# A change to a kernel

A Trainium2 kernel in Tile. Each change is traced through the code before it is run; then its result is given, and at the end why.

## The inputs

From the reference program:

~~~python
D_MODEL = 1024
BATCH = 1
SEQ = 256
DEPTH = 1
GRID_W = 64
CTX_LEN = 256
HEAD_DIM = 64
EPS = 1e-6
ATTN_HEADS = 8
ATTN_KV_HEADS = 2
ATTN_GROUP = ATTN_HEADS // ATTN_KV_HEADS
ATTN_WIDTH = ATTN_HEADS * HEAD_DIM
ATTN_KV_WIDTH = ATTN_KV_HEADS * HEAD_DIM
Q_BLOCK = 128
ROPE_THETA = 10000.0
HYENA_WIDTH = 256
HYENA_ORDER = 2
HYENA_SHORT = 3
HYENA_BANDS = 16
HYENA_POS_DIM = 1 + 2 * HYENA_BANDS
HYENA_FILTER_HIDDEN = 64
HYENA_DECAY_TARGET = 1e-2
HYENA_FAST_DECAY = 0.3
HYENA_SLOW_DECAY = 1.5
RWKV_HEADS = 4
RWKV_WIDTH = RWKV_HEADS * HEAD_DIM
RWKV_DECAY_RANK = 64
RWKV_ICLR_RANK = 64
RWKV_GATE_RANK = 128
RWKV_GN_EPS = 64e-5
RWKV_SPLITS = (RWKV_WIDTH, RWKV_WIDTH, RWKV_WIDTH, 2 * RWKV_DECAY_RANK, 2 * RWKV_ICLR_RANK, RWKV_GATE_RANK)
RWKV_PROJ = 3 * RWKV_WIDTH + 2 * RWKV_DECAY_RANK + 2 * RWKV_ICLR_RANK + RWKV_GATE_RANK
LRU_WIDTH = 256
LRU_BLOCKS = 4
LRU_BLOCK = LRU_WIDTH // LRU_BLOCKS
LRU_CONV = 4
LRU_C = 8.0
N_BRANCH = 4
N_GROUPS = 4
~~~

## The kernel

This version passes the check below. Parts that the changes do not touch are left out, as marked.

~~~python
import math
from contextlib import ExitStack
import numpy as np
import concourse.bass as bass
import concourse.tile as tile
from concourse import mybir
from concourse._compat import with_exitstack
F32 = mybir.dt.float32
F32R = mybir.dt.float32r
I32 = mybir.dt.int32
AF = mybir.ActivationFunctionType
ALU = mybir.AluOpType
AX = mybir.AxisListType
PSUM = bass.MemoryType.PSUM
D = 1024
S = 256
EPS = 1e-6
NE = 16
NSTAT = 2
RANK = [(3, 0, 128), (4, 0, 128), (2, 0, 96), (0, 0, 64), (0, 64, 64), (5, 0, 64), (5, 64, 64), (6, 0, 64),
        (6, 64, 64), (2, 96, 32), (1, 0, 32), (1, 32, 32), (1, 64, 32), (1, 96, 32)]
NGRP = NSTAT + 1 + max(g for g, _, _ in RANK)
assert len(RANK) == NE - NSTAT
_PV = {}
def _pv_layout():
    off = 0
    for name, n in (
        ("c", 8), ("cc", 8), ("ada_b", 48), ("q_norm", 1), ("k_norm", 1),
        ("hcw", 18), ("hcb", 6), ("fb1", 1), ("fb2", 1), ("skip", 4),
        ("mu", 18), ("w0", 4), ("a0", 4), ("k_k", 2), ("k_a", 2), ("r_k", 2),
        ("ln_w", 2), ("ln_b", 2), ("lcw", 8), ("lcb", 2), ("lba", 4), ("lbx", 4), ("lam", 4),
    ):
        _PV[name] = (off, n)
        off += n
    return off
_NPV = _pv_layout()
def _cols(v):
    return np.ascontiguousarray(v.reshape(-1, 128).T)
def _pack_params(i):
    z = np.zeros(64, np.float32)
    parts = [
        _cols(i["c"]), _cols(i["c_ctx"]), _cols(_by_partition(i["ada_b"])),
        _cols(np.concatenate([i["q_norm"].ravel()] * 2)), _cols(np.concatenate([i["k_norm"].ravel()] * 2)),
        _cols(i["hy_conv_w"]), _cols(i["hy_conv_b"]),
        _cols(np.concatenate([z, i["hy_fb1"].ravel()])), _cols(np.concatenate([i["hy_fb2"].ravel(), z])),
        _cols(i["hy_skip"]), _cols(i["rw_mu"]), _cols(i["rw_w0"]), _cols(i["rw_a0"]),
        _cols(i["rw_k_k"]), _cols(i["rw_k_a"]), _cols(i["rw_r_k"]), _cols(i["rw_ln_w"]), _cols(i["rw_ln_b"]),
        _cols(i["lru_conv_w"]), _cols(i["lru_conv_b"]), _cols(i["lru_ba"]), _cols(i["lru_bx"]), _cols(i["lru_lambda"]),
    ]
    return np.ascontiguousarray(np.concatenate(parts, axis=1), dtype=np.float32)
_CN = {}
_CN_OFF = [0]
def _consts():
    outs = ([], [], [])
    def add(name, a, g=0):
        a = np.asarray(a, np.float32)
        if a.shape[0] < 128:
            a = np.concatenate([a, np.zeros((128 - a.shape[0],) + a.shape[1:], np.float32)])
        a = a.reshape(128, -1)
        _CN[name] = (sum(b.shape[1] for b in outs[g]), a.shape[1])
        outs[g].append(a)
    def add2(name, a):
        add(name, a, 1)
    def add3(name, a):
        add(name, a, 2)
    p = np.arange(128)
    add("ident", np.eye(128))
    add("blk", (p[:, None] // 64 == p[None, :] // 64))
    add("blk2", (p[:, None] // 64 == np.arange(2)[None]))
    t32 = np.arange(256, dtype=np.float32) / np.float32(256)
    bands = np.arange(1, 17, dtype=np.float32)
    ang = (np.float32(2.0 * math.pi) * t32)[:, None] * bands
    feat = np.concatenate([t32[:, None], np.sin(ang.astype(np.float64)), np.cos(ang.astype(np.float64))], 1)
    global _FEAT
    _FEAT = np.ascontiguousarray(feat.T, dtype=np.float32)
    fr = (10000.0 ** (-np.arange(16, dtype=np.float32) / np.float32(16))).astype(np.float32)
    pos = np.stack([np.arange(256) // 64, np.arange(256) % 64], -1).astype(np.float32)
    ra = (pos[..., None] * fr).astype(np.float64)
    cs = np.cos(ra)
    sn = np.sin(ra)
    cT = np.zeros((64, 256))
    sT = np.zeros((64, 256))
    rot = np.zeros((64, 64))
    for d in range(64):
        a, h, f = d // 32, (d // 16) % 2, d % 16
        cT[d] = cs[:, a, f]
        sT[d] = -sn[:, a, f] if h == 0 else sn[:, a, f]
        rot[d + 16 if h == 0 else d - 16, d] = 1.0
    add2("rope", np.concatenate([np.concatenate([cT, sT], 1)] * 2))
    add("rot", np.block([[rot, np.zeros((64, 64))], [np.zeros((64, 64)), rot]]))
    t = np.arange(256)[:, None].astype(np.float64)
# ... lines 92 to 94 left out
    nyq = (-1.0) ** np.arange(256)
    imn = im.copy()
    imn[:, 0] = nyq
    fwd = np.concatenate([re, imn], 1).reshape(2, 128, 512).transpose(1, 0, 2)
    add2("dft", fwd)
    dl = np.linspace(-math.log(1e-2) / 1.5, -math.log(1e-2) / 0.3, 256, dtype=np.float32)
    dec = np.exp((-t32[:, None] * dl).astype(np.float64))
    add2("hydec", dec.reshape(2, 128, 256).transpose(1, 0, 2))
    ir = 2 * re.T / 512
    ir[0] = 1.0 / 512
    ii = 2 * im.T / 512
    ii[0] = nyq / 512
    add2("idft", np.concatenate([ir, ii], 0).reshape(4, 128, 256).transpose(1, 0, 2))
    s64 = p % 64
    tt = np.arange(64)
    st0, st1 = s64[:, None] < tt, s64[:, None] > tt
    lo = p[:, None] < 64
    add("mask0", np.concatenate([st0, st0], 1))
    add("mask1", np.concatenate([np.where(lo, st1, st0), np.where(lo, st0, st1)], 1))
    add("late1", st1[:, :32])
    add("inc0", s64[:, None] <= tt)
    add("inc1", s64[:, None] >= tt)
    add("half", np.concatenate([s64[:, None] < 32, s64[:, None] >= 32], 1))
    rm = np.ones((128, 512))
    rm[:, ::64] = 0
    add("rm", rm)
    add3("tri", p[:, None] < p[None, :])
    row = lambda v: np.broadcast_to(np.asarray(v, np.float32).ravel(), (128, np.size(v)))
    add3("iota", row(np.arange(256)))
    add3("iota1", row(np.arange(1, 129)))
    i4 = np.arange(4)
    add3("tie", row(np.where(i4[None, :] < i4[:, None], -1.2e-38, 0.0)))
    nd = len(RANK)
    add3("rev", row(nd - 1 - np.arange(nd)))
    add3("eid", row(NSTAT + np.arange(nd)))
    add3("gpbase", row(256 * np.arange((NGRP + 1) // 2)))
    add3("sbase", row(128 * np.arange(NSTAT)))
    add3("scap", row([128] * NSTAT))
    add3("rbase", row([128 * (NSTAT + g) + o for g, o, n in RANK]))
    add3("rcap", row([n for g, o, n in RANK]))
    return [np.ascontiguousarray(np.concatenate(o, 1), dtype=np.float32) for o in outs]
_CONST, _CONSTH, _CONSTL = _consts()
T_Q, T_K, T_V, T_HY, T_R, T_RK, T_RV, T_W1, T_A1, T_G1, T_LG, T_LX, T_GT = (
    0, 4, 5, 6, 12, 14, 16, 18, 19, 20, 21, 23, 25)
def _tile_w_in(w):
    w = w.reshape(D, 7296)
    q = w[:, :512].reshape(D, 2, 4, 64).transpose(0, 2, 1, 3).reshape(D, 512)
    w = np.concatenate([q, w[:, 512:]], 1)
    return np.ascontiguousarray(w.reshape(8, 128, 57, 128).transpose(2, 1, 0, 3).reshape(57, 128, 1024))
def _by_partition(w):
    w = w.reshape(-1, 6, D).copy()
    for v in (3, 4):
        w[:, v] = w[:, v].reshape(-1, 128, 8).transpose(0, 2, 1).reshape(-1, D)
    return w.reshape(-1, 6 * D)
def _tile_ada(w):
    w = _by_partition(w.reshape(D, 6 * D))
    return np.ascontiguousarray(w.reshape(8, 128, 12, 512).transpose(2, 1, 0, 3).reshape(12, 128, 4096))
def _blockdiag(i):
    out = np.zeros((128, 2, 2, 2, 128), np.float32)
    for a, name in enumerate(("lru_wa", "lru_wx")):
        w = i[name].reshape(2, 4, 64, 64)
        for d in range(2):
            for n in range(4):
                h = n % 2
                out[h * 64:h * 64 + 64, a, d, n // 2, h * 64:h * 64 + 64] = w[d, n]
    return out.reshape(128, 1024)
def _attn_rows(w):
    return np.ascontiguousarray(w.reshape(2, 4, 64, D).transpose(1, 0, 2, 3).reshape(512, D))
def _filter_pack(i):
    out = np.zeros((128, 1024), np.float32)
    out[:64] = i["hy_f3"].reshape(64, 1024)
    out[64:97, :256] = _FEAT
    out[64:97, 256:320] = i["hy_f1"].reshape(33, 64)
    out[64:128, 320:384] = i["hy_f2"].reshape(64, 64)
    return out
def prepare(i):
    i = {k: np.asarray(v) for k, v in i.items()}
    return {
        "x": i["x"].reshape(S, D), "ctx": i["ctx"].reshape(S, D),
        "ada": _tile_ada(i["ada_w"]), "w_in": _tile_w_in(i["w_in"]),
        "pv": _pack_params(i), "cst": _CONST, "csth": _CONSTH, "cstl": _CONSTL,
        "hfp": _filter_pack(i),
        "rwa": np.concatenate([i["rw_w2"].reshape(128, 256), i["rw_a2"].reshape(128, 256)], 1),
        "rg2": i["rw_g2"].reshape(128, 256),
        "lbd": _blockdiag(i),
        "wb": np.concatenate([_attn_rows(i["w_br_attn"])] + [i[k].reshape(256, D) for k in
                             ("w_br_hyena", "w_br_rwkv", "w_br_lru")], 0),
        "w_out": i["w_out"].reshape(D, D),
        "wr": np.concatenate([i["moe_w_grp"].reshape(D, 4), i["moe_w_rt"].reshape(D, NE)], 1),
        "br": np.concatenate([i["moe_b_grp"].reshape(1, 4), i["moe_b_rt"].reshape(1, NE)], 1),
        "w1": i["moe_w1"].reshape(NE, D, 512), "w3": i["moe_w3"].reshape(NE, D, 512),
        "w2": i["moe_w2"].reshape(NE, 512, D),
    }
class _Slots:
    def __init__(self, tc):
        self.tc = tc
        self.tag_of = {}
        self.last = {}
    def tile(self, pool, shape, dt, name, tag=None, bufs=1):
        tag = tag or name
        t = pool.tile(shape, dt, name=name, tag=tag, bufs=bufs)
        self.tag_of[t.tensor.name] = (pool.name, tag)
        return t
    def note(self, o, ins):
        n = getattr(getattr(o, "tensor", None), "name", None)
        key = self.tag_of.pop(n, None)
        if key is None:
            return
        if key in self.last:
            self.tc.add_manual_dep(ins.ins, self.last[key].ins.name, mybir.DependencyInfo(
                mybir.DependencyClass.NoSync, mybir.DependencyReason.SCHED_ONLY), reason="slots in order")
        self.last[key] = ins
class _Eng:
    def __init__(self, eng, slots):
        self._e, self._s = eng, slots
    def __getattr__(self, n):
        f = getattr(self._e, n)
        def g(*a, **k):
            r = f(*a, **k)
            self._s.note(k["out"] if "out" in k else a[0], r)
            if k.get("accum_out") is not None:
                self._s.note(k["accum_out"], r)
            return r
        return g
def body(ctx, tc, I, out, dbg=None, upto=None):
    nc = tc.nc
    def after(ins, other):
        tc.add_manual_dep(ins.ins, other.ins.name, mybir.DependencyInfo(
            mybir.DependencyClass.NoSync, mybir.DependencyReason.SCHED_ONLY), reason="loads in order")
    P = 128
    dbg = dbg or {}
    slots = _Slots(tc)
    V, A, G, T, SP = (_Eng(e, slots) for e in (nc.vector, nc.scalar, nc.gpsimd, nc.tensor, nc.sync))
    mul, add, sub = ALU.mult, ALU.add, ALU.subtract
    def tap(name, ap):
        if name in dbg:
            nc.sync.dma_start(dbg[name], ap)
    def pool(name, stack, side="left", space=None):
        k = {"space": space} if space else {"side": side}
        return stack.enter_context(tc.tile_pool(name=name, bufs=1, **k))
# ... lines 235 to 237 left out
    hx = pool("tokens", slate)
    mq = pool("late", slate)
    gp_ = pool("big", ctx, side="right")
    yp = pool("branches", sw, side="right")
# ... lines 242 to 246 left out
    RAW, HI = 3, 3
    MA, MB = 12, 14
    B2, B4, O2, O4 = 9, 7, 7, 2
    def alloc(pool_, shape, tag, bufs, dt=F32):
        def f(name, dt=dt):
            return slots.tile(pool_, [P] + shape, dt, name, tag, bufs)
        return f
    b2, b4, b8 = alloc(mp, [512], "b2", B2), alloc(mq, [32, 32], "b4", B4), alloc(gp_, [2048], "b8", 2)
    o2, o4 = alloc(mp, [512], "o2", O2), alloc(mp, [1024], "o4", O4)
    pj_, mm_, mo_ = alloc(ps, [512], "pj", 2), alloc(ps, [512], "mm", 3), alloc(ps, [512], "mo", 3)
    def pj():
        return pj_("pj")
    def mm():
        return mm_("mm")
    def mo():
        return mo_("mo")
    def act(o, i, f=AF.Copy, **k):
        A.activation(out=o, in_=i, func=f, **k)
    def stt(o, a, s, b, op0=mul, op1=add, eng=V):
        return eng.scalar_tensor_tensor(out=o, in0=a, scalar=s, in1=b, op0=op0, op1=op1)
    def ts(o, a, s1, s2=None, op0=mul, op1=add, eng=V):
        if s2 is None:
            eng.tensor_scalar(out=o, in0=a, scalar1=s1, scalar2=None, op0=op0)
        else:
            eng.tensor_scalar(out=o, in0=a, scalar1=s1, scalar2=s2, op0=op0, op1=op1)
    def tt(o, a, b, op=mul, eng=V):
        eng.tensor_tensor(out=o, in0=a, in1=b, op=op)
    def cpy(o, i):
        return V.tensor_copy(out=o, in_=i)
    def red(o, i, op=add):
        return V.tensor_reduce(out=o, in_=i, axis=AX.X, op=op)
    def mmul(o, l, r, start=True, stop=True, shared=False):
        T.matmul(out=o, lhsT=l, rhs=r, start=start, stop=stop, skip_group_check=shared)
    def small(name, shape, bufs=1, p_=cw, dt=F32):
        return slots.tile(p_, [P] + shape, dt, name, name, bufs)
    NCA = 258
    pv = small("pv", [_NPV])
    SP.dma_start(pv, I["pv"])
    ident = small("ident", [128], 1, cp)
    SP.dma_start(ident, I["cst"][:, :128])
    cst = small("cst", [_CONST.shape[1] - 128])
    SP.dma_start(cst[:, :NCA - 128], I["cst"][:, 128:NCA])
    hfp, dft = (b4(q).rearrange("p a b -> p (a b)") for q in ("hfp", "dft"))
    hdh = o4("hdh")
    hdec, hh = hdh[:, :512], hdh[:, 512:]
    SP.dma_start(hfp, I["hfp"])
    SP.dma_start(hdec, I["csth"][:, _CN["hydec"][0]:_CN["hydec"][0] + 512])
    SP.dma_start(dft, I["csth"][:, _CN["dft"][0]:_CN["dft"][0] + 1024])
    xin = slots.tile(gp_, [P, 4, D], F32, "xin", "b16", 1)
    SP.dma_start(xin[:, 0:2], I["ctx"].rearrange("(a p) d -> p a d", p=P))
    SP.dma_start(xin[:, 2:4], I["x"].rearrange("(a p) d -> p a d", p=P))
    def pc(name):
        o, n = _PV[name]
        return pv[:, o:o + n]
    def cn(name):
        o, n = _CN[name]
        return cst[:, o - 128:o - 128 + n]
    def ch_(name):
        o, n = _CN[name]
        return I["csth"][:, o:o + n]
    def tr(o, i):
        T.transpose(out=o, in_=i, identity=ident[:i.shape[0], :i.shape[0]])
    def rsqrt(y, x, tag="", p_=cw):
        t = small("rsq" + tag, [16], 1, p_)[:, :x.free_size()]
        V.tensor_scalar(out=t.bitcast(I32), in0=x.bitcast(I32), scalar1=1, scalar2=None, op0=ALU.arith_shift_right)
        ts(y.bitcast(I32), t.bitcast(I32), -1.0, float(0x5f3759df))
        for _ in range(3):
            stt(t, y, -0.5, y, mul, mul)
            tt(t, t, x)
            stt(y, t, 1.5, y, add, mul)
    def head_rsqrt(sqs, scale, eps, n, psa, big, tag):
        na = n // 128
        nt = len(sqs)
        pn = psa()
        for i, sq in enumerate(sqs):
            for a in range(na):
                c = (i * na + a) * 2
                mmul(pn[:, c:c + 2], sq[:, a * 128:(a + 1) * 128], cn("blk2"))
        k = 2 * nt * na
        x, y = small("hrx" + tag, [16])[:, :k], small("hry" + tag, [16])[:, :k]
        ts(x, pn[:, :k], scale, eps)
        rsqrt(y, x, tag)
        yb = big("hrb")
        if len(yb.shape) == 3:
            yb = yb.rearrange("p a b -> p (a b)")
        yb = yb.rearrange("p (k h d) -> p k h d", h=2, d=64)[:, :k // 2]
        cpy(yb, y.rearrange("p (a h) -> p a h", h=2).unsqueeze(3).to_broadcast([P, k // 2, 2, 64]))
        r = []
        for i in range(nt):
            pb = psa()
            for a in range(na):
                mmul(pb[:, a * 128:(a + 1) * 128], yb[:, i * na + a].rearrange("p h d -> p (h d)"), ident)
            r.append(pb[:, :n])
        return r
    ones = small("ones", [128], 1, cp)
    V.memset(ones, 1.0)
    sT = small("sT", [8, 32])
    V.memset(sT, 0.0)
    th = small("th", [16])
    act(th, pv[:, 0:16], AF.Tanh, scale=0.5)
    ts(th, th, 0.5, 0.5)
    tt(sT[:, :, 0:2], pv[:, 0:16].rearrange("p (v j) -> p j v", v=2), th.rearrange("p (v j) -> p j v", v=2))
    adaT = small("adaT", [48, 2])
    def rawt():
        return slots.tile(wr_, [P, 1024], F32, "raw", "raw", RAW)
    ada_loads = []
    def ada_block(b, psa):
        pa = psa()
        for q in range(4):
            w = b4("adaw").rearrange("p a b -> p (a b)")
            ada_loads.append(SP.dma_start(w, I["ada"][b, :, q * 1024:(q + 1) * 1024]))
            for jj in range(2):
                j = 2 * q + jj
                for g in range(4):
                    mmul(pa[32 * g:32 * g + 32, :128], sT[:, j, :],
                         w[:, jj * 512 + g * 128:jj * 512 + g * 128 + 128], j == 0, j == 7)
        row = small("arow", [128])
        act(row, pa[:, :128])
        pt = psa()
        tr(pt[:, :128], row)
        tt(adaT[:, 4 * b:4 * b + 4, :], pt[:, :128].rearrange("p (g r) -> p g r", r=32)[:, :, 0:2],
           pc("ada_b")[:, 4 * b:4 * b + 4].unsqueeze(2).to_broadcast([P, 4, 2]), add)
    c2 = small("c2", [2, 8], 1, cp)
    gg = []
    def ada_rows():
        gg.append(b8("gg").rearrange("p (v d) -> p v d", v=2))
        for b in range(4, 12):
            v, hf = b // 2, b % 2
            if v in (2, 5):
                acc = gg[0][:, v // 5, hf * 512:hf * 512 + 512]
            else:
                acc = slots.tile(mq, [P, 768], F32, "acc", "kr", 4)[:, :512]
            for g in range(4):
                act(acc[:, g * 128:g * 128 + 128], ident, AF.Copy, scale=pc("ada_b")[:, 4 * b + g:4 * b + g + 1])
            for q in range(4):
                w = b4("adaw").rearrange("p a b -> p (a b)")
                SP.dma_start(w, I["ada"][b, :, q * 1024:(q + 1) * 1024])
                for jj in range(2):
                    stt(acc, w[:, jj * 512:jj * 512 + 512], sT[:, 2 * q + jj, 0:1], acc)
                if q == 3:
                    pa = mo()
                    if v in (2, 5):
                        mmul(pa, ones, acc)
                        act(acc, pa, AF.Copy, scale=0.5 if v == 2 else 1.0)
                    else:
                        for g in range(4):
                            mmul(pa[:, g:g + 1], acc[:, g * 128:g * 128 + 128], ones[:, 0:1])
                        ts(c2[:, v - 3, 4 * hf:4 * hf + 4], pa[:, 0:4], 1.0 if v == 4 else 0.0, None, add)
                yield
    rows_left = ada_rows()
    def ada_step(n=1):
        for _ in range(n):
            next(rows_left, None)
    ss, rs = small("ss", [4]), small("rs", [4])
    junk = b8("junk")[:, :D]
    for a in range(4):
        act(junk, xin[:, a], AF.Square, accum_out=ss[:, a:a + 1])
    ts(ss, ss, 1.0 / D, EPS)
    rsqrt(rs, ss)
    for a in range(4):
        ts(xin[:, a], xin[:, a], rs[:, a:a + 1])
    hcx = [[slots.tile(hx if s_ else keep, [P, 8, 256], F32R, f"h{s_}{q}", f"h{s_}{q}", 1) for q in range(2)] for s_ in range(2)]
    xts = []
    for j in range(8):
        pt = mo()
        for a in range(4):
            tr(pt[:, a * 128:(a + 1) * 128], xin[:, a, j * 128:(j + 1) * 128])
        xt = b2("xt")
        xts.append(xt)
        (act if j % 2 else cpy)(xt, pt)
    sc1 = small("sc1", [8, 2])
    for k in range(2):
        for b in (k, 2 + k):
            ada_block(b, pj)
        ts(sc1[:, 4 * k:4 * k + 4], adaT[:, 8 + 4 * k:12 + 4 * k, :], 1.0, None, add)
        for j in range(4 * k, 4 * k + 4):
            for s_ in range(2):
                v = 1 - s_
                hi, lo = hcx[s_][0][:, j], hcx[s_][1][:, j]
                f = xts[j][:, s_ * 256:s_ * 256 + 256]
                act(hi, f, AF.Identity, scale=sc1[:, j, v:v + 1], bias=adaT[:, j, v:v + 1])
                ts(f, f, sc1[:, j, v:v + 1], adaT[:, j, v:v + 1])
                tt(lo, f, hi.bitcast(F32), sub, eng=G if s_ == 0 else V)
    MAGIC = 12582912.0
    hdec = hdec.rearrange("p (a c) -> p a c", a=2)
    dft3 = dft.rearrange("p (a f) -> p a f", a=2)
    def sine(o, p, b, rows):
        a_ = o2("sin")[rows]
        a, k = a_[:, :256], a_[:, 256:]
        ts(a, p, b, None, add)
        ts(k, a, 1.0 / (2 * math.pi), MAGIC)
        ts(k, k, MAGIC, None, sub)
        stt(a, k, -6.28125, a)
        stt(a, k, -(2 * math.pi - 6.28125), a)
        ts(a, a, 3.1415925, -3.1415925, ALU.min, ALU.max)
        act(o, a, AF.Sin)
    lo_, hi_ = slice(0, 64), slice(64, 128)
    pf = mm()
    mmul(pf[hi_, :256], hfp[64:97, 256:320], hfp[64:97, 0:256])
    sine(hh[hi_, :256], pf[hi_, :256], pc("fb1")[hi_], hi_)
    pf = mm()
    mmul(pf[lo_, :256], hfp[hi_, 320:384], hh[hi_, :256])
    sine(hh[lo_, :256], pf[lo_, :256], pc("fb2")[lo_], lo_)
    spec = []
    for o in range(2):
        hn = [o2(f"hn{a}").rearrange("p (d c) -> p d c", d=2) for a in range(2)]
        pt = mm()
        rcb = o4("hrc")
        for a in range(2):
            pf = mm()
            mmul(pf, hh[lo_, a * 128:a * 128 + 128], hfp[lo_, o * 512:(o + 1) * 512])
            tt(hn[a], pf.rearrange("p (d c) -> p d c", d=2), hdec[:, a:a + 1].to_broadcast([P, 2, 256]))
            ab = rcb[:, 512:]
            act(ab, hn[a].rearrange("p d c -> p (d c)"), AF.Abs)
            mmul(pt, ones, ab, a == 0, a == 1)
        V.memset(hn[0][0:1, 1], 0.0)
        rc = rcb[:, :512]
        act(rc[:, 256:], pt[:, :256])
        tt(rc[:, 256:], pt[:, 256:], rc[:, 256:], add)
        V.reciprocal(out=rc[:, :256], in_=rc[:, 256:])
        rb = rc[:, :256].unsqueeze(1).to_broadcast([P, 2, 256])
        sm, df = (o2(n).rearrange("p (a c) -> p a c", a=2) for n in ("hsm", "hdf"))
        for a in range(2):
# ... lines 470 to 479 left out
        re_, im_ = (slots.tile(*((yp, [P, 512], F32, n, "yhy") if o and n == "sim" else (mp, [P, 512], F32, n, "spec", 3)))
# ... lines 481 to 483 left out
        tt(im_[0:1, 0], pD[0:1, :256], rc[0:1, :256])
        spec.append((re_, im_))
    cnt = [0]
    def split(w, hf, eng=None):
        hi = slots.tile(wp, [P, 512], F32R, "whi", "whi", HI)
        lo = slots.tile(wp, [P, 512], F32R, "wlo", "wlo", HI)
        w = w[:, hf * 512:hf * 512 + 512]
        act(hi, w)
        cnt[0] += 1
        tt(lo, w, hi.bitcast(F32), sub, eng=eng or (G if cnt[0] % 2 else V))
        return hi, lo
    def proj(tile_i, both):
        w = rawt()
        SP.dma_start(w, I["w_in"][tile_i])
        p = pj()
        for hf in range(2):
            hi, lo = split(w, hf)
            for s_ in ((0, 1) if both else (1,)):
                o = p[:, s_ * 256:(s_ + 1) * 256] if both else p[:, 0:256]
                for jj in range(4):
                    j = 4 * hf + jj
                    ws = slice(jj * 128, (jj + 1) * 128)
                    mmul(o, hi[:, ws], hcx[s_][0][:, j], j == 0 and s_ == (0 if both else 1), False, both)
                    mmul(o, hi[:, ws], hcx[s_][1][:, j], False, False, both)
                    mmul(o, lo[:, ws], hcx[s_][0][:, j], False, j == 7, both)
        return p if both else p[:, 0:256]
    after(A.dma_start(cst[:, NCA - 128:], I["cst"][:, NCA:]), ada_loads[-1])
    muc = small("muc", [9])
    mu = pc("mu")
    tt(muc, mu[:, 0:9], mu[:, 9:18], add)
    ts(muc, muc, -1.0, 1.0)
    def shift_mix(o, p, m, n):
        o3 = o.rearrange("p (n t) -> p n t", n=n)
        p3 = p.rearrange("p (n t) -> p n t", n=n)
        act(o, p, AF.Copy, scale=muc[:, m:m + 1])
        stt(o3[:, :, 1:], p3[:, :, :-1], mu[:, m:m + 1], o3[:, :, 1:])
        stt(o3[:, :, :-1], p3[:, :, 1:], mu[:, 9 + m:10 + m], o3[:, :, :-1])
    low = b8("low").rearrange("p (q t) -> p q t", q=4)
    rwa, tw, a1 = (low[:, q] for q in range(3))
    rw2, ra2 = rwa[:, :256], rwa[:, 256:]
    after(A.dma_start(rwa, I["rwa"]), ada_loads[-1])
    hp = small("hp", [16])
    hw0, ha0, kah, kac = hp[:, 0:4], hp[:, 4:8], hp[:, 8:10], hp[:, 10:12]
    ts(hw0, pc("w0"), 0.5)
    ts(ha0, pc("a0"), 0.5)
    ts(kah, pc("k_a"), 0.5)
    ts(kac, pc("k_a"), -0.5, 1.0)
    shift_mix(tw, proj(T_W1, True), 6, 2)
    act(tw, tw, AF.Tanh)
    shift_mix(a1, proj(T_A1, True), 7, 2)
    kT = [b2(f"kT{i}") for i in range(2)]
    vT = [b2(f"vT{i}") for i in range(2)]
    kk = [b2(f"kk{i}") for i in range(2)]
    for i in range(2):
        shift_mix(kT[i], proj(T_RK + i, True), 2 + i, 2)
    for i in range(2):
        shift_mix(vT[i], proj(T_RV + i, True), 4 + i, 2)
    sqs = []
    for i in range(2):
        act(kk[i], kT[i], AF.Copy, scale=pc("k_k")[:, i:i + 1])
        sq = b2("sq")
        act(sq, kk[i], AF.Square)
        sqs.append(sq)
    for i, pb in enumerate(head_rsqrt(sqs, 1.0, 1e-12, 512, mm, b4, "r")):
        tt(kk[i], pb, kk[i])
    rT = [slots.tile(mp, [P, 256], F32, f"rT{i}", f"rT{i}", 1) for i in range(2)]
    for i in range(2):
        shift_mix(rT[i], proj(T_R + i, False), i, 1)
    gs = slots.tile(mp, [P, 256], F32, "gs", "gs", 1)
    shift_mix(gs, proj(T_G1, False), 8, 1)
    act(gs, gs, AF.Tanh, scale=0.5)
    ts(gs, gs, 0.5, 0.5)
    fch = small("fch", [2, 2, 8])
    kds = [slots.tile(mp, [P, 256], F32, f"kds{i}", f"kds{i}", 1) for i in range(2)]
    Xs = slots.tile(gp_, [P, 32, 2, 64], F32, "Xs", "b16", 1)
    QX = b8("QX").rearrange("p (d h i c s) -> p d h i c s", d=2, i=2, h=2, c=4)
    AT1 = slots.tile(mp, [P, 16, 32], F32, "AT1", "at1", 1)
    KR = [[slots.tile(mq, [P, 768], F32, f"kr{d}{i}", "kr", 4) for i in range(2)] for d in range(2)]
    DN = [[None] * 2 for d in range(2)]
    def Kt(d, i, c8):
        o = c8 * 64 if c8 < 4 else 256 + (c8 - 4) * 128
        return KR[d][i][:, o:o + 64]
    def Rt(d, i, c8):
        o = 320 + (c8 - 4) * 128
        return KR[d][i][:, o:o + 64]
    def natural(src, name, big, psa, n=4):
        o = big(name).rearrange("p (a c) -> p a c", a=4)
        pb = psa()
        for a in range(n):
            tr(pb[:, a * 128:(a + 1) * 128], src[:, a * 128:(a + 1) * 128])
        act(o.rearrange("p a c -> p (a c)"), pb)
        return o
    Vn = b4("Vn").rearrange("p a b -> p (a b)").rearrange("p (t i c) -> p t i c", t=4, i=2)
    for i in range(2):
        pb = mm()
        for a in range(4):
            tr(pb[:, a * 128:(a + 1) * 128], vT[i][:, a * 128:(a + 1) * 128])
        act(Vn[:, :, i], pb.rearrange("p (a c) -> p a c", a=4))
    ne = -math.exp(-0.5)
    hne = small("hne", [1])
    V.memset(hne, 0.5 * ne)
    def unit_keys(i, d):
# ... lines 586 to 588 left out
        lw = b2(f"kt{d}{i}")
        act(lw, pz, AF.Tanh, scale=0.5, bias=hw0[:, c:c + 1])
        act(lw, lw, AF.Identity, scale=0.5 * ne, bias=hne)
        L = b2("L")
        r_ = slice(None, None, -1) if d else slice(None)
        V.tensor_tensor_scan(out=L[:, r_], data0=cn("rm"), data1=lw[:, r_], initial=0.0, op0=mul, op1=add)
        e_ = 0 if d else 63
# ... lines 596 to 603 left out
        act(f[:, 0:7], f[:, 0:7], AF.Exp, scale=0.5)
        le = small("le", [8, 1], 2)
        ts(le, Lc[:, :, e_:e_ + 1], -0.5)
        tt(Lc, Lc, le.to_broadcast([P, 8, 64]), add)
        Lm = L
        E3 = b2("E3")
        act(E3, Lm, AF.Exp, scale=-1.0)
# ... lines 611 to 615 left out
        tt(lw, Lm, lw, sub, eng=G)
        act(lw, lw, AF.Exp)
        tt(KR[d][i][:, :256], kk[i][:, :256], lw[:, :256], eng=G)
        tt(KRx[:, :, 0], ch(kk[i][:, 256:]), ch(lw[:, 256:]))
        pa = mm()
        mmul(pa, ra2[64 * d:64 * d + 64, i * 128:(i + 1) * 128], a1[64 * d:64 * d + 64, :])
        ta = b2("ta")
        act(ta, pa, AF.Tanh, scale=0.5, bias=ha0[:, c:c + 1])
        kd = b2("kd")
        ts(kd, ta, kah[:, i:i + 1], kac[:, i:i + 1], eng=V)
        tt(kd, kd, kT[i], eng=V)
# ... lines 627 to 630 left out
        KN = b4("KN").rearrange("p a b -> p (a b)")
# ... lines 632 to 637 left out
    def unit_products(i, d, KN):
        for h in range(2):
            hs = slice(64 * h, 64 * h + 64)
            m = 16 * d + 8 * i + 4 * h
            pc_, px_ = mm(), mm()
            for c8 in range(8):
                c = c8 % 2
                vs, us = slice(64 * c, 64 * c + 64), slice(64 - 64 * c, 128 - 64 * c)
                kd_, nb_ = (KN[hs, (2 * c8 + q) * 64:(2 * c8 + q) * 64 + 64] for q in (c, 1 - c))
                Kc = Kt(d, i, c8)[hs]
                if c8 < 4:
                    o = slice(c8 * 64, c8 * 64 + 64)
                    mmul(pc_[vs, o], kd_, Kc)
                    mmul(pc_[us, o], *((Kc, nb_) if d else (nb_, Kc)))
                else:
                    k0 = 256 + (c8 - 4) * 128
                    o = slice((c8 - 4) * 128, (c8 - 4) * 128 + 128)
                    KRc = KR[d][i][hs, k0:k0 + 128]
                    mmul(px_[vs, o], kd_, KRc)
# ... lines 657 to 661 left out
                if d:
                    mmul(pc_[us, 256 + (c8 // 2) * 32:288 + (c8 // 2) * 32], nb_, Kc[:, :32])
            mk = cn(f"mask{d}").rearrange("p (c t) -> p c t", c=2).unsqueeze(1).to_broadcast([P, 2, 2, 64])
            p4 = px_.rearrange("p (t c q s) -> p t c q s", t=2, c=2, q=2)
            tt(Xs[:, m:m + 2], pc_[:, :256].rearrange("p (t c s) -> p t c s", t=2, c=2), mk)
            tt(Xs[:, m + 2:m + 4], p4[:, :, :, 0], mk)
            if d:
                tt(AT1[:, m - 16:m - 12], pc_[:, 256:384].rearrange("p (t s) -> p t s", t=4),
                   cn("late1").unsqueeze(1).to_broadcast([P, 4, 32]))
            tt(QX[:, d, h, i], px_.rearrange("p (c q s) -> p c q s", c=4, q=2)[:, :, 1],
               cn(f"inc{d}").unsqueeze(1).to_broadcast([P, 4, 64]))
        dn = DN[d][i] = b4("dn").rearrange("p a b -> p (a b)").rearrange("p (c k) -> p c k", c=8)
        for c2 in range(2):
            pb = mm()
            for c4 in range(4):
                o = (4 * c2 + c4) * 128
                tr(pb[:, c4 * 128:c4 * 128 + 128], KN[:, o:o + 128])
            act(dn[:, 4 * c2:4 * c2 + 4].rearrange("p c k -> p (c k)"), pb)
    units = [(0, 0), (0, 1), (1, 0), (1, 1)]
    KNs = []
    for n, u in enumerate(units):
        KNs.append(unit_keys(*u))
        if n:
            unit_products(*units[n - 1], KNs[n - 1])
    unit_products(*units[-1], KNs[-1])
    ylr = slots.tile(yp, [P, 2, 256], F32, "ylr", "ylr", 1)
    lcw = pc("lcw")
    xcs = []
    for i in range(2):
        p = proj(T_LX + i, True)
        xc = o2("xc")
        xcs.append(xc)
        act(xc, p, AF.Identity, scale=lcw[:, 2 + i:3 + i], bias=pc("lcb")[:, i:i + 1])
        x3, p3 = xc.rearrange("p (n t) -> p n t", n=2), p.rearrange("p (n t) -> p n t", n=2)
        stt(x3[:, :, 1:], p3[:, :, :-1], lcw[:, i:i + 1], x3[:, :, 1:])
        stt(x3[:, :, :-1], p3[:, :, 1:], lcw[:, 4 + i:5 + i], x3[:, :, :-1])
        stt(x3[:, :, :-2], p3[:, :, 2:], lcw[:, 6 + i:7 + i], x3[:, :, :-2])
    kp = proj(T_K, True)
    sq = o2("ksq")
    act(sq, kp, AF.Square)
    kf = o2("kf")
    act(kf, kp, AF.Copy, scale=pc("k_norm"))
    tt(kf, head_rsqrt([sq], 1.0 / 64, EPS, 512, mo, o4, "o")[0], kf)
    rot = cn("rot")
    rp = slots.tile(yp, [P, 512], F32, "rope", "yrw", 1)
    after(A.dma_start(rp, ch_("rope")), ada_loads[-1])
    rpc, rps = rp[:, :256], rp[:, 256:]
    def rope(x, t=None):
        pr = mo()[:, :256]
        mmul(pr, rot, x)
        t = o2("rop")[:, :256] if t is None else t
        tt(t, pr, rps)
        tt(x, x, rpc, eng=G)
        tt(x, x, t, add, eng=G)
    rope(kf[:, 256:])
    vs = o2("vs")
    act(vs, proj(T_V, True))
    vn = natural(vs, "vn", o2, mo)
    yat = slots.tile(yp, [P, 4, 256], F32, "yat", "yat", 1)
    rqx, rq = small("rqx", [4, 4]), small("rq", [4, 4])
    for i in range(4):
        p = proj(T_Q + i, False)
        sqt, q_ = o2("qsq"), yat[:, i]
        sq = sqt[:, :256]
        act(sq, p, AF.Square)
        act(q_, p, AF.Copy, scale=pc("q_norm"))
        pq = mo()
        for a in range(2):
            mmul(pq[:, a * 2:a * 2 + 2], sq[:, a * 128:a * 128 + 128], cn("blk2"))
# ... lines 731 to 734 left out
    for i in range(2):
        pg = proj(T_LG + i, False)
        g0 = ylr[:, i]
        act(g0, pg, AF.Square)
        ts(g0, g0, 0.044715, 1.0)
        tt(g0, g0, pg)
        act(g0, g0, AF.Tanh, scale=math.sqrt(2 / math.pi))
        stt(g0, g0, 1.0, pg, add, mul)
    TTf = b8("TT")
    TT = TTf.rearrange("p (m t) -> p m t", m=32)
    Lq, Xq = (TTf[:, k * 1024:k * 1024 + 1024].rearrange("p (a b) -> p a b", a=32) for k in range(2))
    tq_ = slots.tile(mp, [P, 2, 128], F32, "tq", "zs", 1).rearrange("p i v -> p (i v)")
    for q in range(4):
        rows = slice(32 * q, 32 * q + 32)
        V.transpose(out=Lq[rows], in_=Xs[rows, :, 1 - q // 2, 32 * (q % 2):32 * (q % 2) + 32].rearrange("p m t -> p t m"))
    V.memset(Xq, 0.0)
    V.memset(Xq.rearrange("p a b -> p (a b)")[:, ::33], 1.0)
    for j in range(31):
        n, w = 31 - j, j + 1
        tq = tq_[:, :n * w].rearrange("p (a b) -> p a b", a=n)
        tt(tq, Lq[:, j + 1:, j:j + 1].to_broadcast([P, n, w]), Xq[:, j:j + 1, :w].to_broadcast([P, n, w]))
        tt(Xq[:, j + 1:, :w], Xq[:, j + 1:, :w], tq, add)
    VA, VB = b4("VA"), b4("VB")
# ... lines 758 to 772 left out
    Psb = slots.tile(mp, [P, 16, 32], F32, "Psb", "at1", 1).rearrange("p a b -> p (a b)")
# ... lines 774 to 788 left out
    Sts = [slots.tile(mp, [P, 2, 2, 128], F32, f"St{k}", f"St{k}", 1) for k in range(2)]
    for k in range(2):
        G.memset(Sts[k], 0.0)
    py = mm().rearrange("p (i c s) -> p i c s", i=2, c=4)
    first = True
    hv = [slice(0, 64), slice(64, 128)]
    for step in range(8):
        So, Sn = Sts[step % 2], Sts[(step + 1) % 2]
        st = []
        for d in range(2):
            c8 = order[d][step]
            c = c8 % 2
            VU = slots.tile(mp, [P, 2, 128], F32, f"VU{d}", f"VU{d}", 1)
# ... lines 802 to 813 left out
        zs = slots.tile(mp, [P, 2, 128], F32, "zs", "zs", 1)
# ... lines 815 to 844 left out
    def kr(name):
        return slots.tile(mq, [P, 768], F32, name, "kr", 4)
# ... lines 847 to 869 left out
    yrw = slots.tile(yp, [P, 512], F32, "yrw", "yrw", 1).rearrange("p (i t) -> p i t", i=2)
# ... lines 871 to 878 left out
    hd = slots.tile(keep, [P, 2048], F32, "hd", "h00", 1)
# ... lines 880 to 889 left out
        act(z, p, AF.Identity, scale=hcw[:, 6 + c:7 + c], bias=pc("hcb")[:, c:c + 1])
# ... lines 891 to 899 left out
    act(l1, l1, AF.Exp, scale=-1.0)
# ... lines 901 to 931 left out
        act(w2_, w2_, AF.Sqrt, scale=0.25)
# ... lines 933 to 952 left out
    yhy = slots.tile(yp, [P, 2, 256], F32, "yhy", "yhy", 1)
    y = z6[0]
    def long_conv(o, y):
        pt = mo()
# ... lines 957 to 966 left out
        R_, I_ = (q.rearrange("p (f c) -> p f c", f=2) for q in (pR, pI))
# ... lines 968 to 978 left out
        tt(s1, s1, t1, add, eng=G)
# ... lines 980 to 1032 left out
    gates = [slots.tile(keep, [P, 8, 256], F32, "gates0", "h01", 1)]
    def gate(n_, m):
        act(gates[n_][:, m], proj(T_GT + 8 * branches[n_][0] + m, False), AF.Tanh, scale=0.5)
# ... lines 1036 to 1040 left out
    g16 = slots.tile(gp_, [P, 2, 8, 256], F32, "gates", "b16", 1)
    gates += [b8("gates").rearrange("p (m t) -> p m t", m=8), g16[:, 0], g16[:, 1]]
    branches = ((3, ylr, 2), (2, yrw, 2), (0, yat, 4), (1, yhy, 2))
    def gates_of(n_):
        for m in range(8):
            for _ in range(2 if m % 3 == 0 else 1):
                ada_step()
            gate(n_, m)
# ... lines 1049 to 1068 left out
    def merge(n_):
        nonlocal mh, ml, pw
        br, yb, nk = branches[n_]
        for k2 in range(nk // 2):
            a = slots.tile(mg, [P, 512], F32R, "yh", "yh", 2)
            b = slots.tile(mg, [P, 512], F32R, "yl", "yl", 2)
# ... lines 1075 to 1091 left out
            for m in range(0, 8, 2):
# ... lines 1093 to 1103 left out
                W_ = 1 if n_ == 3 else 2
# ... lines 1105 to 1128 left out
    x2 = slots.tile(post, [P, 2, D], F32, "x2", "x2", 1)
    A.dma_start(x2, I["x"].rearrange("(a p) d -> p a d", p=P))
    late = slots.tile(post, [P, _CONSTL.shape[1]], F32, "cstl", "cstl", 1)
    A.dma_start(late, I["cstl"])
    def cl(name):
        o, n = _CN[name]
        return late[:, o:o + n]
    merge(1)
    merge(2)
    wr, bias = small("wr", [8, 20], 1, post), small("bias", [20], 1, post)
# ... lines 1139 to 1141 left out
    pa = pj()
# ... lines 1143 to 1151 left out
    for a in range(2):
        for hf in range(2):
            hs = slice(hf * 512, hf * 512 + 512)
            t = slots.tile(mg, [P, 512], F32, "gpw", "yh" if a else "yl", 2)
# ... lines 1156 to 1173 left out
    def sm(name, shape, bufs=1, dt=F32):
        return small(name, shape, bufs, p2, dt)
    rx = sm("rx", [2])
    cnt_w = slots.tile(p2, [P, 2, 128], F32R, "cntw", "cntw", 1)
# ... lines 1178 to 1226 left out
    def hb():
        return hb_("hb")
    def mb():
        return mb_("mb")
    h2h, h2l = (slots.tile(p2, [P, 2, 8, 128], F32R, n, n, 1) for n in ("h2h", "h2l"))
    for a in range(2):
        xv = x2[:, a].rearrange("p (c j) -> p j c", j=8)
        act(h2h[:, a], xv, AF.Copy, scale=rx[:, a:a + 1])
        if a:
            for hf in range(2):
                t = slots.tile(p2, [P, 512], F32, "sct", "sct", 2)
# ... lines 1238 to 1280 left out
    NP = (NGRP + 1) // 2
# ... lines 1282 to 1291 left out
    g16 = slots.tile(gp_, [P, 2, 2048], F32, "g16", "b16", 1)
    gT = g16[:, 0].rearrange("p (j s) -> p j s", j=8)
    places = []
    wb_ = [slots.tile(p_, [P, 1024], F32, f"w{n}{k}", f"w{n}{k}", 1)
           for p_, n, m in ((moeC, "C", 4), (moeD, "D", 3), (moeB, "B", MB - 7)) for k in range(m)]
    for pl_, tag, n, b in ((keep, "h00", 2, 1), (moeA, "wA", MA, 1), (keep, "h01", 2, 1), (gp_, "b8", 2, 2)):
        w = slots.tile(pl_, [P, n, 1024], F32, "w" + tag, tag, b)
# ... lines 1299 to 1310 left out
        jj = j // 4
# ... lines 1312 to 1322 left out
    def eid(e):
        if isinstance(e, int):
            return e
        if e not in regs:
            r = e[1]
            regs[e] = nc.values_load(eidi[0:1, r:r + 1], engines=[mybir.EngineType.SP], min_val=0, max_val=NE - 1,
                                     skip_runtime_bounds_check_because="sum over a one-hot of 16 experts")
        return regs[e]
    def subs(o, n):
        if n == 96:
            return [(o, 64), (o + 64, 32)]
        return [(o, n)]
    Dw, Dt = (gg[0][:, 0, k * 512:k * 512 + 512].rearrange("p (a s) -> p a s", a=2) for k in range(2))
    def gather(gp):
        Dh = slots.tile(p2, [P, 2, 256], F32R, "Dh", "Dh", 1)
# ... lines 1338 to 1366 left out
    def expert_up(g, between):
# ... lines 1368 to 1389 left out
        DT = slots.tile(p2, [P, 256], F32R, "DT", "DT", 3)
        ts(DT, pd[:, :256], 0.0, None, ALU.is_gt)
        a_ = slots.tile(p2, [P, 512], F32, "act", "act", 1)
# ... lines 1393 to 1395 left out
    def hidden(a_, rows):
        pt = mb()
        for j in range(4):
            tr(pt[:, j * 128:j * 128 + rows.stop], a_[rows, j::4])
        aT = slots.tile(p2, [P, 4, 128], F32, "aT", "aT", 1)
        act(aT[:, :, rows], pt.rearrange("p (j s) -> p j s", j=4)[:, :, rows])
        return aT
    def w2s(g):
        if g not in down_w:
            down_w[g] = [[wload("w2", eid(e), j) for e, _, _ in groups[g]] for j in range(4)]
        return down_w[g]
    ov = out.rearrange("(a p) d -> p a d", p=P)
    def parts(py, yh, yl, rows, cw_, cs):
        t = slots.tile(p2, [P, 512], F32, "sct", "sct", 2)[:, :cs.stop - cs.start]
        tt(t[rows], py[rows], gg[0][rows, 1, cs])
        act(yh[rows, cs], t[rows], AF.Copy, scale=cw_[rows])
        stt(yl[rows, cs], t[rows], cw_[rows], yh[rows, cs].bitcast(F32), mul, sub)
    def scatter(yh, yl, rows, DT, cs):
        for a in range(2):
            as_ = slice(a * 128, a * 128 + 128)
            po = mb()[:, :cs.stop - cs.start]
            mmul(po, DT[rows, as_], yh[rows, cs], True, False)
            mmul(po, DT[rows, as_], yl[rows, cs], False, True)
            tt(x2[:, a, cs], po, x2[:, a, cs], add)
    halves = [slice(0, 512), slice(512, 1024)]
    def expert_down(g, aT, rows, cw_, DT):
        yh, yl = (slots.tile(p2, [P, 1024], F32R, n, n, 1) for n in ("yeh", "yel"))
# ... lines 1423 to 1452 left out
    def turn_over(g):
        if g >= 0:
            state[g]["aT"] = hidden(*state[g]["u"][:2])
    def down(g):
        if g >= 0:
            a_, rows, cw_, DT = state[g]["u"]
            state[g]["y"] = expert_down(g, state[g]["aT"], rows, cw_, DT)
    def add_up(g):
        if g >= 0:
            a_, rows, cw_, DT = state[g]["u"]
            for cs in halves:
                scatter(*state[g]["y"], rows, DT, cs)
# ... lines 1465 to 1478 left out
    with tc.If(over > 0):
# ... lines 1480 to 1482 left out
        for a in range(2):
            hs_ = slots.tile(p2, [P, 8, 128], F32, "yeh", "yeh", 1)
# ... lines 1485 to 1492 left out
        for e in range(NE):
            w13 = [[wload(name, e, q) for q in range(4)] for name in ("w1", "w3")]
            w2_ = [wload("w2", e, q) for q in range(4)]
            for a in range(2):
# ... lines 1497 to 1503 left out
                a_ = slots.tile(p2, [P, 512], F32, "act", "act", 1)
# ... lines 1505 to 1509 left out
                aT = slots.tile(p2, [P, 4, 128], F32, "aT", "aT", 1)
                act(aT.rearrange("p j s -> p (j s)"), pt)
                for hf in range(2):
# ... lines 1513 to 1516 left out
                    t = slots.tile(p2, [P, 512], F32, "sct", "sct", 2)
# ... lines 1518 to 1523 left out
def tile_hybrid_mixers_moe(ctx: ExitStack, tc: tile.TileContext, inputs, out):
    body(ctx, tc, inputs, out)
def kernel(**inputs):
# ... lines 1527 to 1531 left out
    for name, a in prepare(inputs).items():
        a = np.ascontiguousarray(a)
        arrays[f"in_{name}_dram"] = a
        aps[name] = nc.dram_tensor(f"in_{name}_dram", a.shape, mybir.dt.from_np(a.dtype), kind="ExternalInput").ap()
    out = nc.dram_tensor("out_0_dram", (S, D), F32, kind="ExternalOutput").ap()
# ... lines 1537 to 1541 left out
~~~

## The check

Each version is built for the chip and then run in the instruction-level simulator with its race detector on. The run must end, and the outputs must be finite and agree with the reference within bounds. A version can fail by a data race, a semaphore race, a deadlock, NaN or inf, wrong values, a read of memory that it has not written, or a refusal by the build. The simulator fills memory that was never written with NaN and refuses most reads of bytes that still belong to an earlier tile. Tile gives a tile its slot at its first write; tiles of one tag take their slots in the order in which the code first writes them, while other ready work may be reordered; a deadlock over slots is found when the kernel is built. The race detector takes semaphore waits and drains, with what follows from them, as order. Queue order serves between TensorE's matmuls and transposes, except in the row-tile case below; on another engine it does not order a compute instruction's write after an earlier compute instruction's read, whatever the distance. It also counts as data races, when nothing orders them, two engines on one PSUM bank and 32-partition quadrant, reads included; two matmuls from different row tiles of one tiling mode into one bank and quadrant; and two Pool instructions in which different Q7 cores both read or both write the same 16 partitions, the cores being counted from each operand's start partition. A wait on an engine's compute instruction covers its earlier compute instructions. Most reads of SBUF or PSUM bytes last written under another tensor's name are refused, padding included.

## Change 1, to the kernel above

~~~diff
--- before.py
+++ after.py
@@ -147,8 +147,10 @@
         w[:, v] = w[:, v].reshape(-1, 128, 8).transpose(0, 2, 1).reshape(-1, D)
     return w.reshape(-1, 6 * D)
 def _tile_ada(w):
-    w = _by_partition(w.reshape(D, 6 * D))
-    return np.ascontiguousarray(w.reshape(8, 128, 12, 512).transpose(2, 1, 0, 3).reshape(12, 128, 4096))
+    w = _by_partition(w.reshape(D, 6 * D)).reshape(D, 6, D)
+    sets = [np.concatenate([w[:, 1, h], w[:, 0, h]], 1) for h in (slice(0, 512), slice(512, 1024))]
+    sets += [w[:, v] for v in range(2, 6)]
+    return np.ascontiguousarray(np.stack(sets).reshape(6, 8, 128, D))
 def _blockdiag(i):
     out = np.zeros((128, 2, 2, 2, 128), np.float32)
     for a, name in enumerate(("lru_wa", "lru_wx")):
@@ -171,7 +173,7 @@
     i = {k: np.asarray(v) for k, v in i.items()}
     return {
         "x": i["x"].reshape(S, D), "ctx": i["ctx"].reshape(S, D),
-        "ada": _tile_ada(i["ada_w"]), "w_in": _tile_w_in(i["w_in"]),
+        "ada": _tile_ada(i["ada_w"]), "adab": i["ada_b"].reshape(6, D)[2::3].copy(), "w_in": _tile_w_in(i["w_in"]),
         "pv": _pack_params(i), "cst": _CONST, "csth": _CONSTH, "cstl": _CONSTL,
         "hfp": _filter_pack(i),
         "rwa": np.concatenate([i["rw_w2"].reshape(128, 256), i["rw_a2"].reshape(128, 256)], 1),
@@ -346,53 +348,72 @@
     act(th, pv[:, 0:16], AF.Tanh, scale=0.5)
     ts(th, th, 0.5, 0.5)
     tt(sT[:, :, 0:2], pv[:, 0:16].rearrange("p (v j) -> p j v", v=2), th.rearrange("p (v j) -> p j v", v=2))
-    adaT = small("adaT", [48, 2])
+    adaT = small("adaT", [8, 2])
+    sc1 = small("sc1", [8, 2])
+    sc1b = small("sc1b", [8])
+    ts(sc1b, pc("ada_b")[:, 8:16], 1.0, None, add)
     def rawt():
         return slots.tile(wr_, [P, 1024], F32, "raw", "raw", RAW)
     ada_loads = []
-    def ada_block(b, psa):
-        pa = psa()
-        for q in range(4):
-            w = b4("adaw").rearrange("p a b -> p (a b)")
-            ada_loads.append(SP.dma_start(w, I["ada"][b, :, q * 1024:(q + 1) * 1024]))
-            for jj in range(2):
-                j = 2 * q + jj
-                for g in range(4):
-                    mmul(pa[32 * g:32 * g + 32, :128], sT[:, j, :],
-                         w[:, jj * 512 + g * 128:jj * 512 + g * 128 + 128], j == 0, j == 7)
-        row = small("arow", [128])
-        act(row, pa[:, :128])
-        pt = psa()
-        tr(pt[:, :128], row)
-        tt(adaT[:, 4 * b:4 * b + 4, :], pt[:, :128].rearrange("p (g r) -> p g r", r=32)[:, :, 0:2],
-           pc("ada_b")[:, 4 * b:4 * b + 4].unsqueeze(2).to_broadcast([P, 4, 2]), add)
+    def ada_tile(pa, s_, j, w):
+        ada_loads.append(SP.dma_start(w, I["ada"][s_, j]))
+        for g in range(4):
+            mmul(pa[32 * g:32 * g + 32, :256], sT[:, j, :], w[:, g * 256:g * 256 + 256], j == 0, j == 7)
+    def ada_first(s_):
+        pa = pj()
+        for j in range(8):
+            ada_tile(pa, s_, j, rawt() if j % 3 == 2 else b4("adaw").rearrange("p a b -> p (a b)"))
+        row = small("arow", [256])
+        act(row, pa[:, :256])
+        pt = pj()
+        for h in range(2):
+            tr(pt[:, h * 128:h * 128 + 128], row[:, h * 128:h * 128 + 128])
+        p4 = pt[:, :256].rearrange("p (h g r) -> p g h r", h=2, g=4)
+        for o, b_, g in ((sc1, sc1b, 0), (adaT, pc("ada_b")[:, 0:8], 2)):
+            js = slice(4 * s_, 4 * s_ + 4)
+            tt(o[:, js].rearrange("p (g h) r -> p g h r", h=2), p4[:, g:g + 2, :, 0:2],
+               b_[:, js].rearrange("p (g h) -> p g h", h=2).unsqueeze(3).to_broadcast([P, 2, 2, 2]), add)
     c2 = small("c2", [2, 8], 1, cp)
     gg = []
     def ada_rows():
         gg.append(b8("gg").rearrange("p (v d) -> p v d", v=2))
-        for b in range(4, 12):
-            v, hf = b // 2, b % 2
+        bias = slots.tile(mq, [P, 768], F32, "bias", "kr", 4)
+        for v in range(2, 6):
+            pa = mo()
             if v in (2, 5):
-                acc = gg[0][:, v // 5, hf * 512:hf * 512 + 512]
+                A.dma_start(bias[0:1, :768], I["adab"][v // 5:v // 5 + 1, :768])
+                b_ = slots.tile(mq, [P, 768], F32, "bias", "kr", 4)
+                A.dma_start(b_[0:1, :256], I["adab"][v // 5:v // 5 + 1, 768:])
+            for j in range(8):
+                w = b4("adaw").rearrange("p a b -> p (a b)")
+                SP.dma_start(w, I["ada"][v, j])
+                for g in range(4):
+                    mmul(pa[32 * g:32 * g + 32, :256], sT[:, j, :], w[:, g * 256:g * 256 + 256], j == 0,
+                         j == 7 and v in (3, 4))
+                if j < 7:
+                    yield
+            row = small("arow", [256])
+            if v in (2, 5):
+                for g in range(4):
+                    mmul(pa[32 * g:32 * g + 32, :256], ones[0:1, 0:32],
+                         bias[0:1, g * 256:g * 256 + 256] if g < 3 else b_[0:1, :256], False, True)
+            act(row, pa[:, :256])
+            if v in (2, 5):
+                for h in range(2):
+                    pb = mo()
+                    for g in range(2):
+                        k = 32 * (2 * h + g)
+                        mmul(pb[:, g * 256:g * 256 + 256], ones[k:k + 1], row[k:k + 1])
+                    act(gg[0][:, v // 5, h * 512:h * 512 + 512], pb, AF.Copy, scale=0.5 if v == 2 else 1.0)
+                if v == 2:
+                    bias = slots.tile(mq, [P, 768], F32, "bias", "kr", 4)
             else:
-                acc = slots.tile(mq, [P, 768], F32, "acc", "kr", 4)[:, :512]
-            for g in range(4):
-                act(acc[:, g * 128:g * 128 + 128], ident, AF.Copy, scale=pc("ada_b")[:, 4 * b + g:4 * b + g + 1])
-            for q in range(4):
-                w = b4("adaw").rearrange("p a b -> p (a b)")
-                SP.dma_start(w, I["ada"][b, :, q * 1024:(q + 1) * 1024])
-                for jj in range(2):
-                    stt(acc, w[:, jj * 512:jj * 512 + 512], sT[:, 2 * q + jj, 0:1], acc)
-                if q == 3:
-                    pa = mo()
-                    if v in (2, 5):
-                        mmul(pa, ones, acc)
-                        act(acc, pa, AF.Copy, scale=0.5 if v == 2 else 1.0)
-                    else:
-                        for g in range(4):
-                            mmul(pa[:, g:g + 1], acc[:, g * 128:g * 128 + 128], ones[:, 0:1])
-                        ts(c2[:, v - 3, 4 * hf:4 * hf + 4], pa[:, 0:4], 1.0 if v == 4 else 0.0, None, add)
-                yield
+                pb = mo()
+                for j in range(8):
+                    k = 32 * (j // 2)
+                    mmul(pb[:, j:j + 1], row[k:k + 1, (j % 2) * 128:(j % 2) * 128 + 128], ones[k:k + 1, 0:1])
+                stt(c2[:, v - 3], pb[:, 0:8], 1.0 if v == 4 else 0.0, pc("ada_b")[:, 8 * v:8 * v + 8], add, add)
+            yield
     rows_left = ada_rows()
     def ada_step(n=1):
         for _ in range(n):
@@ -414,11 +435,8 @@
         xt = b2("xt")
         xts.append(xt)
         (act if j % 2 else cpy)(xt, pt)
-    sc1 = small("sc1", [8, 2])
     for k in range(2):
-        for b in (k, 2 + k):
-            ada_block(b, pj)
-        ts(sc1[:, 4 * k:4 * k + 4], adaT[:, 8 + 4 * k:12 + 4 * k, :], 1.0, None, add)
+        ada_first(k)
         for j in range(4 * k, 4 * k + 4):
             for s_ in range(2):
                 v = 1 - s_
~~~

### Trace

1. The hunks, in order.
- `_tile_ada`: host layout becomes `(6, 8, 128, 1024)`; sets 0 and 1 hold 512 scale columns (`w[:, 1, h]`) then 512 shift columns (`w[:, 0, h]`).
- `prepare`: new input `adab`, rows 2 and 5 of `ada_b`, shape `(2, 1024)`.
- `adaT` shrinks to `[8, 2]`, `sc1` moves up, new `sc1b` `[8]`.
- `ada_block` becomes `ada_tile`/`ada_first`: weights in tags `raw` and `b4`, PSUM tag `pj`, `arow` grows to 256 columns.
- `ada_rows`: matmuls into tag `mo`, bias tiles in tag `kr`, K=1 matmuls on single rows of `row`.
- The modulation loop calls `ada_first(k)`.

2. Who writes `sc1b`, `sc1`, `adaT` before the first read? `ts(sc1b, pc("ada_b")[:, 8:16], 1.0, None, add)` writes all 8 columns from the loaded `pv`. `ada_first(k)` writes `o[:, js]` with `js` 0:4 and then 4:8, and the loop reads `sc1[:, j]` and `adaT[:, j]` only for j in `4k..4k+3`. The highest `adaT` index is 7, inside the new shape.

3. `ada_first`, accumulation. For j=0, `mmul(pa[32 * g:32 * g + 32, :256], sT[:, j, :], ..., j == 0, j == 7)` starts four groups in quadrants 0 to 3 of one bank. Does a later start clear an earlier group's bits? The Trainium skill, "PSUM — Partial Sum Buffer", gives the zero region as bank × written quadrants, so each group clears only its own. All are K=128 from partition 0: one row tile, four column tiles. Output is 256 fp32 columns, half a bank, and `act(row, pa[:, :256])` reads exactly those on 128 partitions.

4. `ada_first`, indices. `row[32g+r, c]` is column `g*256+c` of the set for vector r. After the two transposes, `pt[p, h*128+32g+r]` is set column `g*256+h*128+p`, which matches `(h g r)` with h=2, g=4, r=32. Groups 0,1 are scale features `512 s_ + (2g+h)*128 + p`, so j = `4 s_ + 2g + h`, matching `(g h)` in `o`. Groups 2,3 are shift, with bias `ada_b[:, 0:8]`. For s_=1, g=1, h=1: feature 896+p, j=7, bias column 15 plus one. The values agree with the old ones.

5. Slots in `ada_first`. j=2 and j=5 take `raw` (3 slots, empty at that point). j=0,1,3,4,6,7 take `b4` (7 slots), two held by `hfp` and `dft`, five free. The sixth `adaw` waits for the j=0 matmuls, which wait on nothing later. `pa` and `pt` use the two `pj` slots and are released by `act` and the two `tt`. No cycle forms here.

6. How far does `ada_rows` run? Each v yields 7 times inside the j loop and once at the end: 8 yields, 32 in all, equal to the old 8×4. `gates_of` gives 11 steps per call (m=0,3,6 twice). The other callers are left out. With the same total, the tail of v=2 executes on the 8th step and the tail of v=5 on the 32nd, as the old last block did.

7. Bias tiles, v=2. `bias[0:1, :768]` and `b_[0:1, :256]` are written by DMA, in the order of their `tile` calls. The matmul `ones[0:1, 0:32]` × `bias[0:1, g*256:...]` reads columns 0:768 of partition 0 for g=0..2 and `b_` for g=3, all written. It has K=1 at partition 0, no start flag, and accumulates on bits set by j=0..7. All four stand in row tile 0 and write different quadrants. The earlier K=128 matmuls into the same quadrants are of another tiling mode. The third `bias` is first written at v=5, so it takes no slot until then. At most two `kr` slots are held here against one before; the other `kr` users at that time are left out.

8. PSUM slots. `pa = mo()` now stays live over 8 steps, while `gate` projections use `pj`. In the tail `pa` is released by `act(row, ...)`, and two `pb` follow in a tag of 3. The printed lines fit; some other `mo` users are left out. `arow` has one slot and each `row` is released by its matmuls before the next is written.

9. The broadcast, v=2, h=0. `pb = mo()` is one tile, one bank.
- g=0: k=0, `mmul(pb[:, 0:256], ones[0:1], row[0:1])`. K=1, operands start at partition 0, output covers 128 partitions.
- g=1: k=32, `mmul(pb[:, 256:512], ones[32:33], row[32:33])`. Operands start at partition 32, output covers the same 128 partitions of the same bank.
- h=1: a new `pb`, k=64 then k=96, again one bank for both.

The Trainium skill, "TensorE: Matmul & The Clock Gate", states that the row of the tile position follows the start partition of `lhsT`/`rhs`, and that small-K matmuls in distinct row groups run concurrently. So g=0 and g=1 are row tiles 0 and 1, with the same K and M and hence one tiling mode. Starts 0, 32, 64, 96 are legal positions for these one-partition operands, so the operands themselves are allowed.

10. Does anything order g=1 after g=0? They write disjoint columns, 0:256 and 256:512, so no data dependency links them. Both wait for `act(row, pa[:, :256])`, and after that wait they are adjacent on the TensorE queue with no other instruction between. Tile gives these two TensorE instructions queue order only, and the check does not accept queue order across row tiles of one tiling mode that write one bank and quadrant. The Trainium skill, "PSUM — Partial Sum Buffer", says different row tiles cannot access one bank at the same time and that other columns of the same bank and quadrant still collide. All four quadrants are shared. This is a bank conflict on every schedule. The second start flag is harmless for values, since nothing accumulates in `pb`.

11. v=3 and v=4. `mmul(pb[:, j:j + 1], row[k:k + 1, ...], ones[k:k + 1, 0:1])` with `k = 32 * (j // 2)`: j=0,1 at row 0, j=2,3 at 32, j=4,5 at 64, j=6,7 at 96, all into columns 0..7 of one bank on 128 partitions. Three more unordered crossings of row tiles occur, at j=1→2, 3→4, 5→6. The values map correctly: set column `j*128+p` to `c2[:, v-3, j]`, with bias column `8v+j` from the permuted `pv`. The `stt` has one PSUM input and one SBUF input. v=5 repeats step 9.

12. Weighing. Layouts, first writes and printed slot counts close in steps 2 to 8; SBUF growth is about 512 bytes for `arow`. A slot deadlock over `mo` or `kr` would be met first, at build, but the printed lines do not show one. The conflict of step 10 is certain once the v=2 tail runs, at the second `mmul` into the first `pb`, and steps 11 and v=5 repeat it. The forecast is a data race on a PSUM bank between matmuls of row tiles 0 and 1.

Verdict before the run: it fails with a data race (chance of passing: 6 in 100).

### Result

The version failed with a data race.

~~~text
PsumBankConflict: PSUM bank conflict (core 0): PE WRITE(mo_3920) and the earlier PE WRITE(mo_3920) both use PSUM bank 0, partitions 0-31, and nothing orders them: the earlier instruction is PE instruction #2169 and engine PE is only synchronized with PE instructions through #2164. PSUM collision: two Tensor Engine matmuls from different row tiles (stationary operands at SBUF partitions 0 and 32, tiling mode 32x128) write the same PSUM bank quadrant (partitions 0-127 and 0-127) without ordering. The PE array runs different row tiles of one tiling mode concurrently; on trn2 this is NRT error 1004 (PSUM_COLLISION) at 4 or more fp32 columns per matmul and silently wrong sums at 1-2 columns.
Prior Instruction I-3921 :  PE Matmult wait:S[Activation_49]>=300 out=[dt.float32@mo_3920_set:[[512, 128], [1, 256]]] in=[dt.float32@arow_3914_set:[[256, 1], [1, 256]], dt.float32@ones_103_set:[[128, 1], [1, 128]]] start_tensor_calc=True stop_tensor_calc=True tile_size=(32, 128) tile_position=(0, 0) 
Current Instruction I-3922 :  PE Matmult out=[dt.float32@mo_3920_set+256:[[512, 128], [1, 256]]] in=[dt.float32@arow_3914_set+8192:[[256, 1], [1, 256]], dt.float32@ones_103_set+4096:[[128, 1], [1, 128]]] start_tensor_calc=True stop_tensor_calc=True tile_size=(32, 128) tile_position=(32, 0)  update:S[PE_49]+=6
~~~

## Trying a fix

Steps 9 and 10 found this: `mo_3920` is the first `pb` of the broadcast, where I-3921 reads `row` and `ones` at partition 0 and I-3922 at partition 32, both writing partitions 0-127 of bank 0. Step 11's `pb` has the same slip and is mended too.

~~~diff
--- before.py
+++ after.py
@@ -400,10 +400,9 @@
             act(row, pa[:, :256])
             if v in (2, 5):
-                for h in range(2):
+                for g in range(4):
                     pb = mo()
-                    for g in range(2):
-                        k = 32 * (2 * h + g)
-                        mmul(pb[:, g * 256:g * 256 + 256], ones[k:k + 1], row[k:k + 1])
-                    act(gg[0][:, v // 5, h * 512:h * 512 + 512], pb, AF.Copy, scale=0.5 if v == 2 else 1.0)
+                    k = 32 * g
+                    mmul(pb[:, :256], ones[k:k + 1], row[k:k + 1])
+                    act(gg[0][:, v // 5, g * 256:g * 256 + 256], pb[:, :256], AF.Copy, scale=0.5 if v == 2 else 1.0)
                 if v == 2:
                     bias = slots.tile(mq, [P, 768], F32, "bias", "kr", 4)
@@ -412,5 +411,5 @@
                 for j in range(8):
                     k = 32 * (j // 2)
-                    mmul(pb[:, j:j + 1], row[k:k + 1, (j % 2) * 128:(j % 2) * 128 + 128], ones[k:k + 1, 0:1])
+                    mmul(pb[:, j:j + 1], row[:, (j % 2) * 128:(j % 2) * 128 + 128], ident[:, k:k + 1])
                 stt(c2[:, v - 3], pb[:, 0:8], 1.0 if v == 4 else 0.0, pc("ada_b")[:, 8 * v:8 * v + 8], add, add)
             yield
~~~

Each broadcast row tile now writes its own PSUM tile, and reuse of a slot waits for the `act` that read it. The `c2` products use all 128 rows against column `k` of `ident`, so no row tile changes; `row` is fully written and finite. Four `pb` per tail replace two, but each needs one slot and is released at once. The risks are a slot deadlock through left-out `mo` users and a later fault that the first stop hid. Chance of passing: 80 in 100.

The patched version passed the check.

The run confirms that in the patched form neither the broadcast nor the `c2` products conflict and that the four `pb` per tail still get slots; the patched version was not run on a chip. The patch cures the fault: each broadcast matmul writes its own PSUM tile, and the `c2` products stay in one row tile. The four `pb` share the three slots of `mo`, so two of them can still use one bank; the wait for the `act` that read the earlier one then orders the two matmuls. It gives up the 512-column evacuation, with four `act` copies per tail in place of two. The two hunks were not tested apart.

## Why change 1 failed

The deciding rule stands in the message and in the Trainium skill, "PSUM — Partial Sum Buffer": different row tiles of one tiling mode must not write one bank and quadrant unsynchronised, whatever the columns. Both also say that a chip is harmed: error 1004 from 4 fp32 columns up, silently wrong sums at 1-2.

Before the change these products contracted over 128 partitions, `mmul(pa, ones, acc)` and `acc[:, g * 128:g * 128 + 128]` against `ones[:, 0:1]`, so they used one row tile.

The trace in hindsight. Steps 9 and 10 decided it and hold. Step 6 rested on left-out callers of `ada_step`, step 7 on left-out `kr` users and step 8 on left-out `mo` users. The failing run reached this tail, so the build had found no slot deadlock over `kr` or `mo`. The patched version keeps the layouts and the bias matmuls and passes, which settles steps 4 and 7 for the simulator. The `c2` matmuls of step 11 were not reached in the failing run; the patched version reads `row[:, ...]` and `ident[:, k:k + 1]` from partition 0 there, so their failure in the old form was not run.

To carry over. When a change issues small-K matmuls whose operands start at different 32-partition offsets, check whether two of them, from different row tiles of one tiling mode, write the same PSUM bank and quadrant with no wait that orders them. Disjoint columns do not separate them, and queue order on TensorE does not hold across such row tiles; a wait that follows from the earlier matmul's completion does order them.
